# A change to a kernel

A Trainium2 kernel in raw Bass. Each change is traced through the code before it is run; then its result is given, and at the end why.

## The inputs

From the reference program:

~~~python
D_MODEL = 1024
BATCH = 1
SEQ = 2048
DEPTH = 1
N_META = 16
MLA_HEADS = 4
QK_NOPE_DIM = 128
QK_ROPE_DIM = 64
QK_HEAD_DIM = QK_NOPE_DIM + QK_ROPE_DIM
V_HEAD_DIM = 128
Q_LORA_RANK = 256
KV_LORA_RANK = 256
ROPE_THETA = 10000.0
Q_BLOCK = 128
DN_HEADS = 4
DN_HEAD_DIM = 128
DN_WIDTH = DN_HEADS * DN_HEAD_DIM
DN_CONV_WIDTH = 4
DN_CHUNK = 64
MIX_WIDTH = MLA_HEADS * V_HEAD_DIM + DN_WIDTH
IN_COLS = Q_LORA_RANK + KV_LORA_RANK + QK_ROPE_DIM + 3 * DN_WIDTH + DN_WIDTH + 2 * DN_HEADS
D_FF = 2816
FFN_CONV_WIDTH = 3
NORM_EPS = 1e-6
kernel_name = "hymba_mla_gdn_convglu_layer"
_drawn_inputs = setup_inputs
def setup_inputs(seed: int = 0) -> dict:
    key = jax.random.key(seed)
    ks = jax.random.split(key, 26)
    f32 = jnp.float32
    nrm = lambda k, shape, scale: jax.random.normal(k, shape, f32) * scale
    gain = lambda k, shape: 1.0 + 0.02 * jax.random.normal(k, shape, f32)
    Ld = DEPTH
    dt = jnp.exp(jax.random.uniform(ks[14], (Ld, DN_HEADS), f32, math.log(1e-3), math.log(1e-1)))
    return {
        "x": nrm(ks[0], (BATCH, SEQ, D_MODEL), 1.0),
        "meta_tokens": nrm(ks[1], (N_META, D_MODEL), 1.0),
        "attn_norm_w": gain(ks[2], (Ld, D_MODEL)),
        "w_in": nrm(ks[3], (Ld, D_MODEL, IN_COLS), D_MODEL ** -0.5),
        "q_a_norm_w": gain(ks[4], (Ld, Q_LORA_RANK)),
        "w_q_b": nrm(ks[5], (Ld, Q_LORA_RANK, MLA_HEADS * QK_HEAD_DIM), Q_LORA_RANK ** -0.5),
        "kv_a_norm_w": gain(ks[6], (Ld, KV_LORA_RANK)),
        "w_kv_b": nrm(ks[7], (Ld, KV_LORA_RANK, MLA_HEADS * (QK_NOPE_DIM + V_HEAD_DIM)), KV_LORA_RANK ** -0.5),
        "q_norm_w": gain(ks[8], (Ld, QK_HEAD_DIM)),
        "k_norm_w": gain(ks[9], (Ld, QK_HEAD_DIM)),
        "mla_out_norm_w": gain(ks[10], (Ld, V_HEAD_DIM)),
        "dn_conv_w": nrm(ks[11], (Ld, DN_CONV_WIDTH, 3 * DN_WIDTH), DN_CONV_WIDTH ** -0.5),
        "dn_A_log": jnp.log(jax.random.uniform(ks[12], (Ld, DN_HEADS), f32, 1.0, 16.0)),
        "dn_dt_bias": dt + jnp.log(-jnp.expm1(-dt)),
        "dn_out_norm_w": gain(ks[13], (Ld, DN_HEAD_DIM)),
        "w_out": nrm(ks[15], (Ld, MIX_WIDTH, D_MODEL), MIX_WIDTH ** -0.5),
        "ffn_norm_w": gain(ks[16], (Ld, D_MODEL)),
        "w_gate": nrm(ks[17], (Ld, D_MODEL, D_FF), D_MODEL ** -0.5),
        "w_up": nrm(ks[18], (Ld, D_MODEL, D_FF), D_MODEL ** -0.5),
        "ffn_conv_w": nrm(ks[19], (Ld, FFN_CONV_WIDTH, D_FF), FFN_CONV_WIDTH ** -0.5),
        "ffn_conv_b": nrm(ks[20], (Ld, D_FF), 0.01),
        "w_down": nrm(ks[21], (Ld, D_FF, D_MODEL), D_FF ** -0.5),
    }
def setup_inputs(seed=0):
    import zlib
    import numpy as np
    out = dict(_drawn_inputs(seed))
    spreads = {}
    factors = {'q_a_norm_w': 4.972,
     'kv_a_norm_w': 2.909,
     'q_norm_w': 4.541,
     'k_norm_w': 4.69,
     'mla_out_norm_w': 11.256,
     'dn_out_norm_w': 21.721,
     'ffn_norm_w': 4.694,
     'ffn_conv_b': 27.318}
    for name, (base, spread) in spreads.items():
        noise = np.random.default_rng([zlib.crc32(name.encode()), seed]).standard_normal(out[name].shape)
        drawn = base * np.exp(spread * noise) if base else spread * noise
        out[name] = __import__('jax').numpy.asarray(drawn.astype(out[name].dtype))
    for name, factor in factors.items():
        out[name] = (out[name] * factor).astype(out[name].dtype)
    return out
~~~

## The kernel

This version passes the check below. Parts that the changes do not touch are left out, as marked.

~~~python
import collections
from contextlib import ExitStack
import numpy as np
import concourse.bass as bass
from concourse import mybir
F32 = mybir.dt.float32
F32R = mybir.dt.float32r
ALU = mybir.AluOpType
ACT = mybir.ActivationFunctionType
AX = mybir.AxisListType
P = 128
SEQ = 2048
# ... lines 13 to 16 left out
D = 1024
KD = D // P
HEADS = 4
NOPE, ROPE, VD = 128, 64, 128
QK = NOPE + ROPE
HALF = ROPE // 2
LORA = 256
# ... lines 24 to 26 left out
CHUNKS = (DN_PAD + L) // CHUNK
# ... lines 28 to 33 left out
FT = D_FF // P
# ... lines 35 to 61 left out
def steps(eng, n, *parts):
    first, last = min(o for o, _ in parts), max(o for o, _ in parts)
# ... lines 64 to 88 left out
    def sems(self, name, n=2):
        return [self.sem(f"{name}{i}") for i in range(n)]
# ... lines 91 to 100 left out
def stage_project(nc, A, S):
    with ExitStack() as ctx:
# ... lines 103 to 121 left out
        lat_st, first = r.sb("lat_st", [P, 6]), S["q_first"]
# ... lines 123 to 171 left out
        def _(pool):
# ... lines 173 to 192 left out
            for j in range(PAIRS):
                w, to = wd[j % 2], td
# ... lines 195 to 214 left out
        def _(act):
# ... lines 216 to 218 left out
            def front(t):
# ... lines 220 to 226 left out
                act.activation(ss[s][:, 1:2], ss[s][:, 0:1], ACT.Sqrt, bias=eps[:, :],
                               scale=1.0 / D).then_inc(x_root[s], 1)
# ... lines 229 to 330 left out
        def _(pe):
            pe.wait_ge(id_made, 2)
            def turn(t):
# ... lines 334 to 382 left out
def stage_qkv(nc, A, S):
    with ExitStack() as ctx:
# ... lines 385 to 397 left out
        first = S["q_first"]
        def of(t, s):
            return (S["q_lat"][1] if t == 1 else lat[s])[:, :]
        st = [r.sb(f"st{i}", [P, 6]) for i in range(2)]
# ... lines 402 to 434 left out
        turned, qx_ready, kx_ready, stored, v_stored = r.sems("turned"), r.sems("qx_ready"), r.sems("kx_ready"), r.sems("stored"), r.sems("v_stored")
# ... lines 436 to 438 left out
        def _(sp):
# ... lines 440 to 450 left out
            def store(t, s, u):
# ... lines 452 to 454 left out
                for x, to in ((qx, S["qT"]), (kx, S["kT"])):
                    sp.dma_start(to[:, 0:NOPE, cols].rearrange("h d t -> d h t"), x[s][:, 0:4, :]).then_inc(stored[s], 16)
                    for odd in range(2):
                        rows = slice(odd * ROPE, odd * ROPE + ROPE)
                        heads = to.rearrange("(g o) d t -> o g d t", o=2)[odd]
                        sp.dma_start(heads[:, NOPE:QK, cols].rearrange("g d t -> d g t"),
                                     x[s][rows, 4:6, :]).then_inc(stored[s], 16)
# ... lines 462 to 471 left out
            for s in range(2):
                sp.wait_ge(stored[s], 96 * ((TILES + 1 - s) // 2))
# ... lines 474 to 508 left out
        def _(act):
# ... lines 510 to 519 left out
            def latents(t, s, u):
# ... lines 521 to 532 left out
                act.activation(st[s][:, 2:4], st[s][:, 0:2], ACT.Sqrt, bias=eps[:, :],
                               scale=1.0 / LORA).then_inc(lat_root[s], 1)
# ... lines 535 to 562 left out
            def roots(t, s, u):
                act.wait_ge(sums_all[s], u + 1)
                act.activation(hs[s][:, 1, :], hs[s][:, 0, :], ACT.Sqrt, bias=eps[:, :],
                               scale=1.0 / QK).then_inc(roots_made[s], 1)
            def out(t, s, u):
                act.wait_ge(turned[s], u + 1)
                if u:
                    act.wait_ge(stored[s], 96 * u)
# ... lines 571 to 578 left out
        def _(dve):
# ... lines 580 to 583 left out
            def latents(t, s, u):
# ... lines 585 to 587 left out
                dve.reciprocal(st[s][:, 4:6], st[s][:, 2:4]).then_inc(lat_inv[s], 1)
# ... lines 589 to 618 left out
            def scale(t, s, u):
# ... lines 620 to 629 left out
            def out_nope(t, s, u):
                dve.wait_ge(turned[s], u + 1)
                if u:
                    dve.wait_ge(stored[s], 96 * u)
# ... lines 634 to 683 left out
def plain(n, *parts):
    first, last = min(o for o, _ in parts), max(o for o, _ in parts)
    for t in range(-last, n - first):
        for o, part in parts:
            if 0 <= t + o < n:
                part(t + o, (t + o) % 2, (t + o) // 2)
def gates(nc, ctx, A, S, bank, ident, id_made):
    r = Room(nc, ctx, "gt")
    W = NC * 2
# ... lines 693 to 697 left out
    tri, same, only = kqT[:, 0, :], kqT[:, 1, :], [kqT[:, 2 + i, :] for i in range(2)]
    ones = r.sb("ones", [P, 1])
# ... lines 700 to 713 left out
    pA, pB, pC = bank[:, 0:2 * W], bank[:, 2 * W:4 * W], bank[:, 4 * W:4 * W + P]
    pool_step, cleared, masks, loaded = r.sem("pool_step"), r.sem("cleared"), r.sem("masks"), r.sem("loaded")
    chain_v, chain_a = r.sem("chain_v"), r.sem("chain_a")
    sums, turned, stored = r.sem("sums"), r.sem("turned"), r.sem("stored")
    def load(pool):
        assert DN_PAD + N_META == CHUNK
        pool.wait_ge(cleared, 1)
        rows = S["tok"][:, TOKW - 2 * HEADS:TOKW]
        for hh in range(2):
            pool.dma_start(ab[hh * C2:hh * C2 + C2, 1:CHUNKS, :],
                          rows[N_META:L, :].rearrange("(c i) e -> i c e", i=CHUNK)).then_inc(loaded, 16)
            pool.dma_start(ab[hh * C2 + DN_PAD:hh * C2 + C2, 0, :], rows[0:N_META, :]).then_inc(loaded, 16)
        pool.dma_start(bias[:, :], A["dn_dt_bias"][0:1, :].to_broadcast([P, HEADS])).then_inc(loaded, 16)
        pool.dma_start(a_log[:, :], A["dn_A_log"][0:1, :].to_broadcast([P, HEADS])).then_inc(loaded, 16)
    def finished(act):
        act.wait_ge(stored, 16)
    def cleared_made(pool):
        pool.memset(ab[:, :, :], 0.0).then_inc(pool_step, 1)
        pool.wait_ge(pool_step, 1)
        pool.memset(ones[:, :], 1.0).then_inc(cleared, 1)
# ... lines 734 to 752 left out
    def decays(act):
# ... lines 754 to 756 left out
        act.activation(e1[:, :, :], xabs[:, :, :], ACT.Exp, scale=-1.0).then_inc(chain_a, 1)
# ... lines 758 to 766 left out
        for hh in range(2):
            o = act.activation(egl[:, :, :, hh].rearrange("p c g -> p (c g)"), pB[:, hh * W:(hh + 1) * W], ACT.Exp)
        o.then_inc(chain_a, 1)
    def ends(act):
# ... lines 771 to 776 left out
        act.dma_start(S["gcr"], gct).then_inc(stored, 16)
    def vectors(dve):
        n = [0]
        def step(ins, wait=True):
# ... lines 781 to 796 left out
        for hh in range(2):
# ... lines 798 to 801 left out
        for hh in range(2):
            o = dve.memset(g[hh * C2:hh * C2 + 32, 0, :], 0.0)
        step(o)
        for hh in range(2):
# ... lines 806 to 809 left out
        for hh in range(2):
# ... lines 811 to 816 left out
    def products(pe):
# ... lines 818 to 823 left out
        pe.matmul(pB[:, W:2 * W], only[1], gf, start=True, stop=True).then_inc(sums, 1)
    def turn(pe):
# ... lines 826 to 845 left out
        for hh in range(2):
# ... lines 847 to 870 left out
def stage_conv(nc, A, S):
    with ExitStack() as ctx:
# ... lines 873 to 895 left out
        out_act, out_dve, stored, y_stored = r.sem("out_act"), r.sem("out_dve"), r.sem("stored"), [r.sem("y_stored0"), S["cv_y_stored1"]]
# ... lines 897 to 910 left out
        def _(sp):
# ... lines 912 to 922 left out
            def load_delta():
                loaded = S["dn_loaded0"]
                gates_finished(sp)
                sp.wait_ge(stored, 16 * TURNED)
# ... lines 927 to 930 left out
                for hh in range(2):
                    for c in range(2):
                        sp.dma_start(S["dn_kv0"][HALVES[hh], c, :, :], rows[hh, :, c]).then_inc(loaded, 16)
                g_rows = S["gcr"][0:UNITS, :]
                for hh in range(2):
                    sp.dma_start(S["dn_grow0"][HALVES[hh], :, :],
                                 g_rows[:, HALVES[hh]].unsqueeze(0).to_broadcast([C2, UNITS, C2])).then_inc(loaded, 16)
# ... lines 938 to 945 left out
            def store_turned(t, s, u):
                if t < TURNED:
                    sp.wait_ge(out_act, ACT_QUADS * (t + 1))
                    sp.dma_start(S["dtok"][:, t * P:t * P + P].rearrange("(j p) d -> p j d", p=P), ob[:, :, :]).then_inc(stored, 16)
# ... lines 950 to 963 left out
        def _(act):
# ... lines 965 to 989 left out
            def copy(q):
                blocks = QUADS[q][1]
                def run(t, s, u):
                    if t >= TURNED:
                        return
                    if t and q == 0:
                        act.wait_ge(stored, 16 * t)
# ... lines 997 to 1011 left out
        def _(dve):
# ... lines 1013 to 1053 left out
            def out(q):
                blocks = QUADS[q][1]
                def run(t, s, u):
                    if t >= TURNED:
                        return
                    if t and q == 1:
                        dve.wait_ge(stored, 16 * t)
# ... lines 1061 to 1068 left out
        def _(pe):
# ... lines 1070 to 1094 left out
            def turn(q):
                blocks = QUADS[q][1]
                def run(t, s, u):
# ... lines 1098 to 1110 left out
                    for n, j in enumerate(map(int, blocks)):
# ... lines 1112 to 1120 left out
            plain(MT, (0, multiply(0, 0)), (-2, turn(3)), (0, multiply(0, 1)), (-2, turn(4)), (0, multiply(0, 2)),
                  (0, multiply(1, 0)), (-1, turn(0)), (0, multiply(1, 1)), (-1, turn(1)), (0, gates_part(gates_products)),
                  (0, multiply(1, 2)), (0, gates_part(gates_turn)), (-1, turn(2)))
# ... lines 1124 to 1134 left out
DT = -(-CHUNKS // 2)
UNITS = 4
NC = 2 * DT
GLB, NGC, ED, BETA = range(4)
KINDS = 4
C2 = P // 2
HALVES = (slice(0, C2), slice(C2, P))
Q_LOG = -0.5 * float(np.log(P))
def stage_delta(nc, A, S):
    with ExitStack() as ctx:
        r = Room(nc, ctx, "dn")
# ... lines 1146 to 1151 stand in the diff
        kv = [S["dn_kv0"]] + [r.sb(f"kv{i}", [P, 2, 4, P]) for i in range(1, LOADS)]
        grow = [S["dn_grow0"]] + [r.sb(f"grow{i}", [P, UNITS, C2]) for i in range(1, LOADS)]
        gall = [S["dn_gall0"]] + [r.sb(f"gall{i}", [P, UNITS, P]) for i in range(1, LOADS)]
        sqk = r.sb("sqk", [P, UNITS, P])
        sqq = r.sb("sqq", [P, 2, HEADS, C2])
        ss = [r.sb(f"ss{i}", [P, 2 * UNITS]) for i in range(2)]
        lg = [r.sb(f"lg{i}", [P, 2 * UNITS]) for i in range(2)]
        rr = [r.sb(f"rr{i}", [P, 2 * UNITS]) for i in range(2)]
        scs = [r.sb(f"scs{i}", [P, 3, UNITS]) for i in range(2)]
        kscale = [r.sb(f"kscale{i}", [P, UNITS]) for i in range(2)]
        qscale = [r.sb(f"qscale{i}", [P, UNITS]) for i in range(2)]
        offs = [r.sb(f"offs{i}", [P, 2, UNITS, C2]) for i in range(2)]
        dec = r.sb("dec", [P, 2, UNITS, C2])
        egr = r.sb("egr", [P, UNITS, P])
        kbg = [r.sb(f"kbg{i}", [P, UNITS, P]) for i in range(2)]
        vb = [r.sb(f"vb{i}", [P, UNITS, P]) for i in range(2)]
        nn = r.sb("nn", [P, 2, UNITS, C2])
        xx = [r.sb(f"xx{i}", [P, UNITS, 2, C2]) for i in range(2)]
        nt = [r.sb(f"nt{i}", [P, STEPS, UNITS, C2]) for i in range(2)]
        pr = r.sb("pr", [P, UNITS, C2])
        qt = [r.sb(f"qt{i}", [P, UNITS, 2, C2]) for i in range(2)]
        qk = [r.sb(f"qk{i}", [P, UNITS, C2]) for i in range(2)]
        kd = [r.sb(f"kd{i}", [P, UNITS, P]) for i in range(2)]
        wt = [r.sb(f"wt{i}", [P, 2, UNITS, C2]) for i in range(2)]
        uu = [r.sb(f"uu{i}", [P, UNITS, P]) for i in range(2)]
        st = [r.sb(f"st{i}", [P, HEADS, P]) for i in range(2)]
        vn = [r.sb(f"vn{i}", [P, 2, P]) for i in range(2)]
        osb = [r.sb(f"osb{i}", [P, 2, P]) for i in range(2)]
        pK = r.ps("pK", [P, UNITS, 2, C2])
        pB = r.ps("pB", [P, 512])
        pX = [r.ps(f"pX{i}", [P, 512]) for i in range(2)]
        pS = [r.ps(f"pS{i}", [P, 4, P]) for i in range(2)]
        pU = r.ps("pU", [P, UNITS, P])
# ... lines 1185 to 1191 stand in the diff
            r.sems(x) for x in ("small_ready", "kscale_ready", "offs_ready", "dec_strict", "dec_causal", "egr_ready"))
        late_ready, scaled, kk, n_ready, qk_ready = (r.sems(x) for x in ("late_ready", "scaled", "kk", "n_ready", "qk_ready"))
        bt_done, bt_out, x_part, x0_ready, x1_ready, nt_ready = (
# ... lines 1195 to 1202 stand in the diff
            for hh in range(2):
                for c in range(2):
                    queue.dma_start(kv[t % LOADS][HALVES[hh], c, :, :], rows[hh, :, c]).then_inc(loaded[t % LOADS], 16)
        @block.sync
        def _(sp):
            def load(t, s, u):
                if t == 0:
                    return
                if t == 1:
                    sp.wait_ge(S["cv_y_stored1"], 16 * HEADS)
                if t >= LOADS:
                    sp.wait_ge(late_ready[(t - LOADS) % 2], (t - LOADS) // 2 + 1)
# ... lines 1215 to 1219 left out
                for hh in range(2):
                    sp.dma_start(grow[t % LOADS][HALVES[hh], :, :],
                                 g_rows[:, HALVES[hh]].unsqueeze(0).to_broadcast([C2, UNITS, C2])).then_inc(loaded[t % LOADS], 16)
                sp.dma_start(gall[t % LOADS][:, :, :].rearrange("p u n -> p (u n)"),
                             g_rows.rearrange("u n -> (u n)").unsqueeze(0).to_broadcast([P, UNITS * P])).then_inc(loaded[t % LOADS], 16)
            def load_attention(t, s, u):
                if t in (4, 5):
# ... lines 1227 to 1230 left out
                    for half in HALVES:
                        sp.dma_start(f(S["at_qr_lo"][n][half, :]), S["qT"][h, NOPE:QK, cols]).then_inc(S["at_q_loaded"][n], 16)
                if 6 <= t < 6 + AT_GROUPS:
# ... lines 1234 to 1236 left out
                    for half in HALVES:
                        sp.dma_start(S["at_kr_raw"][half, cols], S["kT"][0, NOPE:QK, cols]).then_inc(S["at_loaded"]["kr"][g], 16)
                    sp.dma_start(f(S["at_v"][:, AT_QB * g:AT_QB * g + AT_QB, 1, :]),
                                 S["v"][0, at:at + AT_GW, :].rearrange("(j p) d -> p j d", p=P)).then_inc(S["at_loaded"]["v"][g], 16)
                if t == 6 + AT_GROUPS:
                    for n, name in enumerate(("qT", "kT")):
# ... lines 1243 to 1248 left out
            def store(c):
                def run(t, s, u):
                    sp.wait_ge(o_out[c], t + 1)
                    rows = S["o_dn"][bass.ds(t * P + c * CHUNK, CHUNK), :].rearrange("t (g h d) -> h t g d", h=2, d=P)
                    for hh in range(2):
                        sp.dma_start(rows[hh], osb[c][HALVES[hh], :, :]).then_inc(stored[c], 16)
                return run
            plain(DT, (LOADS, load), (-1, store(0)), (-1, store(1)), (0, load_attention))
            for c in range(2):
                sp.wait_ge(stored[c], 32 * DT)
        @block.gpsimd
        def _(pool):
            pool.memset(st[0][:, :, :], 0.0).then_inc(state_clear, 1)
# ... lines 1262 to 1278 left out
            def late(t, s, u):
                pool.wait_ge(o_out[1], t - 1) if t > 1 else None
# ... lines 1281 to 1285 left out
                pool.tensor_tensor(qt[s][:, :, :, :].rearrange("p (c g) h i -> p c (g h) i", c=2), qT,
                                   egr[:, :, :].rearrange("p (c g) (h i) -> p c (g h) i", c=2, h=2),
                                   ALU.mult).then_inc(late_ready[s], 1)
            def scale(t, s, u):
# ... lines 1290 to 1299 left out
            def start(half, t, s, u, ready):
                pool.tensor_tensor(xx[s][:, :, half, :], nn[:, half, :, :],
                                   level_of[0][:, :].unsqueeze(1).to_broadcast([P, UNITS, C2]), ALU.mult).then_inc(x_part[half], 1)
                pool.wait_ge(x_part[half], t + 1)
                pool.tensor_tensor(xx[s][:, :, half, :], xx[s][:, :, half, :],
                                   ident[:, :].unsqueeze(1).to_broadcast([P, UNITS, C2]), ALU.add).then_inc(ready[s], 1)
# ... lines 1306 to 1318 left out
        def _(act):
            act.preload_act_table_set("natural_log_exp_and_others")
            def square(t, s, u):
# ... lines 1322 to 1324 left out
                act.activation(sqq[:, :, :, :], kqT[t % LOADS][:, HEADS:, :].rearrange("p m (c i) -> p c m i", c=2),
                               ACT.Square).then_inc(squared[s], 1)
            def inverse(t, s, u):
                act.wait_ge(sums[s], u + 1)
                act.wait_ge(late_ready[s], u)
                act.activation(lg[s][:, :], ss[s][:, :], ACT.Ln, bias=eps[:, :]).then_inc(logs[s], 1)
                act.wait_ge(logs[s], u + 1)
                act.activation(rr[s][:, :], lg[s][:, :], ACT.Exp, scale=-0.5).then_inc(roots[s], 1)
            def strict(t, s, u):
# ... lines 1334 to 1338 left out
                for un in range(UNITS):
                    o = act.activation(dec[:, 0, un, :], offs[s][:, 0, un, :], ACT.Exp, bias=scs[s][:, 0, un:un + 1], scale=-1.0)
                o.then_inc(dec_strict[s], 1)
            def causal(t, s, u):
                act.wait_ge(qk_ready[1 - s], u + s)
                for un in range(UNITS):
                    o = act.activation(dec[:, 1, un, :], offs[s][:, 1, un, :], ACT.Exp, bias=scs[s][:, 2, un:un + 1])
                o.then_inc(dec_causal[s], 1)
            def row_decay(t, s, u):
                act.wait_ge(loaded[t % LOADS], 128 * (t // LOADS + 1))
                act.wait_ge(late_ready[1 - s], u + s)
                act.activation(egr[:, :, :], gall[t % LOADS][:, :, :], ACT.Exp, bias=q_log[:, :]).then_inc(egr_ready[s], 1)
            def turned(t, s, u):
# ... lines 1352 to 1354 left out
                act.activation(nn[:, 1, :, :], pB[:, 0:UH].rearrange("p (u n) -> p u n", n=C2), ACT.Copy).then_inc(bt_out[s], 1)
            def level(lv):
                def run(t, s, u):
                    for c in range(2):
                        act.wait_ge(p_done[c], STEPS * t + lv)
                        act.activation(pr[:, 2 * c:2 * c + 2, :], pP[c], ACT.Copy).then_inc(p_out[c], 1)
                return run
            def out(c):
                def run(t, s, u):
                    act.wait_ge(o_done[c], t + 1)
# ... lines 1365 to 1371 stand in the diff
                act.wait_ge(w_done[s], u + 1)
                act.wait_ge(ws[1], t - 1) if t > 1 else None
                for hh in range(2):
                    o = act.activation(wt[s][:, hh, :, :].rearrange("p u n -> p (u n)"),
                                       pS[hh][:, 2:4, :].rearrange("p g n -> p (g n)"), ACT.Copy)
                o.then_inc(w_out[s], 1)
            plain(DT, (0, level(1)), (1, strict), (0, level(2)), (0, level(3)), (-1, out(0)), (0, level(4)), (1, turned),
                  (2, square), (1, causal), (0, level(5)), (1, row_decay), (-1, out(1)), (0, w_part), (2, inverse))
        @block.vector
        def _(dve):
            dve.wait_ge(state_clear, 1)
            def square_sums(t, s, u):
# ... lines 1384 to 1387 left out
                dve.tensor_copy(ss[s][:, UNITS:], pB[:, UH:UH + UNITS]).then_inc(sums[s], 1)
# ... lines 1389 to 1394 left out
            def attention(t, s, u):
                dve.wait_ge(dec_causal[s], u + 1)
                dve.wait_ge(o_done[1], t - 1) if t > 1 else None
                dve.tensor_tensor(qk[s][:, :, :], pK[:, :, 1, :], dec[:, 1, :, :], ALU.mult).then_inc(qk_ready[s], 1)
# ... lines 1399 to 1409 left out
            def u_part(t, s, u):
                dve.wait_ge(u_done[s], 2 * u + 2)
                dve.tensor_copy(uu[s][:, :, :], pU[:, :, :]).then_inc(u_out[s], 1)
            def values(c):
                def run(t, s, u):
                    if c == 0:
                        dve.wait_ge(u_out[s], u + 1)
                    dve.wait_ge(ws[c], t + 1)
                    dve.wait_ge(o_done[c], t)
                    dve.tensor_tensor(vn[c][:, :, :], uu[s][:, 2 * c:2 * c + 2, :], pV, ALU.subtract).then_inc(v_ready[c], 1)
                return run
# ... lines 1421 to 1430 stand in the diff
                            o = dve.scalar_tensor_tensor(
                                out=st[1 - c][:, 2 * gg + hh, :], in0=st[c][:, 2 * gg + hh, :],
                                scalar=egl[:, bass.ds(2 * t + c, 1), gg, hh], in1=pS[hh][:, gg, :],
                                op0=ALU.mult, op1=ALU.add)
                    o.then_inc(s_ready[c], 1)
                return run
            plain(DT, (-1, values(0)), (0, level(1)), (-1, state(0)), (0, level(2)), (1, strict), (0, level(3)),
                  (-1, values(1)), (0, level(4)), (-1, state(1)), (0, level(5)), (2, square_sums), (1, attention), (0, u_part))
        @block.tensor
        def _(pe):
            pe.wait_ge(state_clear, 1)
            def q_norm(t, s, u):
                pe.wait_ge(squared[s], u + 1)
                pe.wait_ge(sums[1 - s], u + s)
                if t >= 1:
# ... lines 1446 to 1453 stand in the diff
                pe.wait_ge(qk_ready[1 - s], u + s)
                for c in range(2):
                    cols = slice(c * CHUNK, c * CHUNK + CHUNK)
                    for gg in range(2):
                        for hh in range(2):
                            m = pe.matmul(pK[HALVES[hh], 2 * c + gg, :, :], kqT[t % LOADS][:, 2 * gg + hh, cols],
                                          kqT[t % LOADS][:, 2 * gg + hh::HEADS, cols], start=True, stop=True)
                m.then_inc(kk[s], 1)
            def turn(t, s, u):
# ... lines 1463 to 1465 left out
                for un in range(UNITS):
                    for rows in HALVES:
                        m = pe.matmul(pB[rows, un * C2:un * C2 + C2], nn[rows, 0, un, :], ident[rows, :], start=True, stop=True)
                m.then_inc(bt_done[s], 1)
            def first(lv):
                def run(t, s, u):
                    if lv == 1:
                        pe.wait_ge(x0_ready[s], u + 1)
                    pe.wait_ge(nt_ready[s], STEPS * u + lv)
                    for c in range(2):
                        pe.wait_ge(x_step[c], STEPS * t + lv - 1)
                        if STEPS * t + lv > 1:
                            pe.wait_ge(p_out[c], STEPS * t + lv - 1)
                        for un in (2 * c, 2 * c + 1):
                            for rows in HALVES:
                                m = pe.matmul(pP[c][rows, un % 2, :], nt[s][rows, lv - 1, un, :], xx[s][rows, un, 0, :],
                                              start=True, stop=True)
                        m.then_inc(p_done[c], 1)
                return run
            def second(lv):
                def run(t, s, u):
                    if lv == 1:
                        pe.wait_ge(x1_ready[s], u + 1)
                    for c in range(2):
                        pe.wait_ge(p_out[c], STEPS * t + lv)
                        for un in (2 * c, 2 * c + 1):
                            if lv < STEPS:
                                for rows in HALVES:
                                    pe.matmul(pQ[c][rows, un % 2, 0, :], xx[s][rows, un, 1, :], pr[rows, un, :], start=True, stop=True)
                            for rows in HALVES:
                                m = pe.matmul(pQ[c][rows, un % 2, 1, :], pr[rows, un, :], xx[s][rows, un, 1, :], start=True, stop=True)
                        m.then_inc(q_done[c], 1)
                return run
            def final(t, s, u):
                pe.wait_ge(scaled[s], u + 1)
                pe.wait_ge(o_out[1], t)
                for c in range(2):
                    pe.wait_ge(x_step[c], STEPS * (t + 1))
                    for un in (2 * c, 2 * c + 1):
                        for rows in HALVES:
                            m = pe.matmul(pU[rows, un, :], xx[s][rows, un, 1, :], vb[s][rows, un, :], start=True, stop=True)
# ... lines 1507 to 1514 stand in the diff
                def run(t, s, u):
                    if c == 0:
                        pe.wait_ge(w_out[s], u + 1)
                        pe.wait_ge(s_ready[1], t)
                        pe.wait_ge(v_ready[1], t)
                    else:
                        pe.wait_ge(s_ready[0], t + 1)
                        pe.wait_ge(v_ready[0], t + 1)
                    for gg in range(2):
                        for hh, rows in enumerate(HALVES):
# ... lines 1525 to 1561 stand in the diff
        r = Room(nc, ctx, "at")
        QB, GW, GROUPS, ORDER, key_part = AT_QB, AT_GW, AT_GROUPS, AT_ORDER, at_key_part
        NG = len(ORDER)
        STEPS = [QB * (g + 1) + 1 for _, g in ORDER]
        SCALE = float(QK) ** -0.5
        NPS, NPT, NPX = 3, 3, 3
        WIDEST = [max(N_META + P * (QB * g + i + 1) for _, g in ORDER[x::2] for i in range(QB)) for x in range(2)]
        def cut(i):
            nb = i + 1
# ... lines 1571 to 1598 left out
        TURN = {x: i for i, x in enumerate([(0, 0)] + [x for n in range(NG) for m in range(STEPS[n]) for x in turns(n, m)]
# ... lines 1600 to 1629 left out
        rows = [[r.sb(f"row{i}_{j}", [P, WIDEST[i] - P * (QB - 1 - j)]) for j in range(QB)] for i in range(2)]
# ... lines 1631 to 1645 left out
        pS = [r.ps(f"pS{i}", [P, 512]) for i in range(NPS)]
        pT = [r.ps(f"pT{i}", [P, QB, P]) for i in range(NPT)]
        pO = [r.ps(f"pO{i}", [P, GW]) for i in range(2)]
# ... lines 1649 to 1656 left out
        o_copied, inverted, o_done, m_stored = (r.sem(x) for x in ("o_copied", "inverted", "o_done", "m_stored"))
        stored = [r.sem("stored0"), S["wo_stored"]]
        block = ctx.enter_context(nc.Block())
        @block.sync
        def _(sp):
            def load_q(n):
# ... lines 1663 to 1668 left out
                for half in HALVES:
                    sp.dma_start(f(qr_lo[s][half, :]), S["qT"][h, NOPE:QK, cols]).then_inc(q_loaded[s], 16)
            def load_part(h, what, g):
# ... lines 1672 to 1684 left out
                else:
                    for half in HALVES:
                        sp.dma_start(kr_raw[half, cols], S["kT"][h, NOPE:QK, cols]).then_inc(loaded[what][g], 16)
# ... lines 1688 to 1700 left out
            sp.wait_ge(stored[0], 16 * (LAST_HEAD // 2 + 1))
            sp.dma_start(first_y[:, 0:DNW], S["o_mla"][0:P, :]).then_inc(S["wo_y_loaded"][0], 16)
            for half, of in ((1, S["o_dn"][DN_PAD + P:DN_PAD + 2 * P, :]), (0, S["o_mla"][P:2 * P, :])):
                sp.dma_start(S["wo_y1"][:, half * HEADS:(half + 1) * HEADS, :], of.rearrange("t (h d) -> t h d", d=P)).then_inc(
                    S["wo_y_loaded"][1], 16)
        @block.gpsimd
        def _(pool):
# ... lines 1708 to 1733 left out
            for n, (h, g) in enumerate(ORDER):
                at = N_META + GW * g
                pool.wait_ge(o_done, n + 1)
                pool.dma_start(S["o_mla"][at:at + GW, h * VD:h * VD + VD].rearrange("(i p) d -> p i d", p=P),
                               o_sb[n % 2][:, :, :]).then_inc(stored[n % 2], 16)
# ... lines 1739 to 1747 left out
            pool.wait_ge(stored[0], 16 * NG // 2)
            pool.wait_ge(m_stored, 16)
        @block.scalar
        def _(act):
# ... lines 1752 to 1777 left out
            def exp(n, i):
# ... lines 1779 to 1781 left out
                row, st = rows[n % 2][i], stat[n % 2]
                act.activation(row[:, 0:w], row[:, 0:w], ACT.Exp, bias=st[:, 0, i:i + 1],
                               accum_out=st[:, 1, i:i + 1]).then_inc(p_ready, 1)
# ... lines 1785 to 1791 left out
            def outputs(n):
                act.wait_ge(pv_done, SB[n + 1])
                if n >= 2:
                    act.wait_ge(t_done, TURN[n - 2, None] + 1)
                act.activation(oT[n % 2][:, :], pO[n % 2][:, :], ACT.Copy).then_inc(o_copied, 1)
# ... lines 1797 to 1801 left out
            def first_gate(i):
# ... lines 1803 to 1807 left out
                act.activation(ez[i], first_z[i], ACT.Exp, scale=-1.0).then_inc(step["z_exp"], 1)
# ... lines 1809 to 1811 left out
            def first_roots():
                act.wait_ge(step["eps_set"], 1)
                act.wait_ge(step["summed"], 1)
                act.activation(out_st[:, 1, :], out_st[:, 0, :], ACT.Ln, bias=eps[:, :], scale=1.0 / P).then_inc(step["log"], 1)
                act.wait_ge(step["log"], 1)
                act.activation(out_st[:, 2, :], out_st[:, 1, :], ACT.Exp, scale=-0.5).then_inc(step["rooted"], 1)
# ... lines 1818 to 1841 left out
            act.activation(om[:, :, :], pO[0][0:N_META, :].rearrange("p (h d) -> p h d", h=HEADS), ACT.Copy).then_inc(meta_act, 1)
# ... lines 1843 to 1862 left out
        def _(dve):
# ... lines 1864 to 1916 left out
            def norm(n):
                dve.wait_ge(t_done, TURN[n, None] + 1)
                dve.wait_ge(inverted, n + 1)
                if n >= 2:
                    dve.wait_ge(stored[n % 2], 16 * (n // 2))
                dve.tensor_tensor(o_sb[n % 2][:, :, :], pT[TURN[n, None] % NPT][:, :, :],
                                  stat[n % 2][:, 2, :].unsqueeze(2).to_broadcast([P, QB, VD]), ALU.mult).then_inc(o_done, 1)
# ... lines 1924 to 1996 left out
        def _(pe):
# ... lines 1998 to 2014 left out
            def turn(n, m):
                x = TURN[n, m]
                if x >= NPT:
                    pe.wait_ge(t_used, x - NPT + 1 - outs_until(x - NPT))
                    if outs_until(x - NPT):
                        pe.wait_ge(o_done, outs_until(x - NPT))
# ... lines 2021 to 2087 left out
    rows = [k_lo[:, i * D:(i + 1) * D] for i in range(2)] + [
        v[:, 4 * i:4 * i + 4, :, :].rearrange("p j x d -> p (j x d)") for i in range(4)]
# ... lines 2090 to 2097 left out
def stage_out(nc, A, S):
    with ExitStack() as ctx:
        r = Room(nc, ctx, "ot")
        NH = 2 * HEADS
# ... lines 2102 to 2106 left out
        T_RING = 3
# ... lines 2108 to 2120 left out
        st = [r.sb(f"st{i}", [P, 3, NH]) for i in range(2)]
# ... lines 2122 to 2126 left out
        U_RING = 6
# ... lines 2128 to 2134 left out
        pU = r.ps("pU", [P, KD, P])
# ... lines 2136 to 2144 left out
        xn_ready, xn_turned, u_out = (r.sems(x) for x in ("xn_ready", "xn_turned", "u_out"))
# ... lines 2146 to 2181 left out
        def _(pool):
# ... lines 2183 to 2208 left out
            def store(t, s, n):
                pool.wait_ge(u_out[s], n + 1)
# ... lines 2211 to 2220 left out
        def _(act):
# ... lines 2222 to 2226 left out
            def opened(t, s, u):
# ... lines 2228 to 2230 left out
                act.activation(ez[s][:, :], z[s][:, :], ACT.Exp, scale=-1.0).then_inc(z_exp[s], 1)
# ... lines 2232 to 2236 left out
            def roots(t, s, u):
                act.wait_ge(summed[s], seen(s, u + 1))
                act.activation(st[s][:, 1, :], st[s][:, 0, :], ACT.Ln, bias=eps[:, :], scale=1.0 / P).then_inc(logs[s], 1)
# ... lines 2240 to 2242 left out
                act.activation(st[s][:, 2, :], st[s][:, 1, :], ACT.Exp, scale=-0.5).then_inc(rooted[s], 1)
# ... lines 2244 to 2253 left out
            def u_part(t, s, n):
# ... lines 2255 to 2260 left out
                act.activation(u[t % U_RING][:, :, :], pU[:, :, :], ACT.Copy).then_inc(u_out[s], 1)
            def norm2(t, s, u):
# ... lines 2263 to 2266 left out
                act.activation(st2[s][:, 1:2], st2[s][:, 0:1], ACT.Ln, bias=eps[:, :], scale=1.0 / D).then_inc(h2_log[s], 1)
# ... lines 2268 to 2283 left out
        def _(dve):
# ... lines 2285 to 2303 left out
            def scale(t, s, u):
# ... lines 2305 to 2313 left out
            def join(t, s, n):
# ... lines 2315 to 2317 left out
                x, v, to = u[(t - 4) % U_RING], u[t % U_RING], t_out[c % T_RING]
# ... lines 2319 to 2354 left out
        def _(pe):
            pe.wait_ge(id_made, 2)
            def turn(t, s, u):
# ... lines 2358 to 2393 left out
GS_ORDER = ("S1", "S2", "S3", "S4", "A11", "A12", "A22")
TD_ORDER = (0, 2, 1, 3)
Down = collections.namedtuple("Down", "loads first_a scalar split_a first_b vector tensor second_split second_count")
def down_parts(nc, ctx, A, S, pM, mem, after, U, bank_out):
# ... lines 2398 to 2428 left out
    def out_place(n):
        _, i, p = outs[n]
        row, col = OUT_CORNER[i]
        first = p // 4 * 1024 + row * 512 + p % 4 * P
        return first, slice(col * N, col * N + N)
    def load_b(sp, b, j):
# ... lines 2435 to 2443 left out
        else:
            ft, half = 2 * j + int(name[1]) - 1, int(name[2]) - 1
# ... lines 2446 to 2463 left out
    def scalar(act):
        def load_y(n):
            first, cols = out_place(n)
# ... lines 2467 to 2469 left out
        def store_y(n):
            first, cols = out_place(n)
# ... lines 2472 to 2598 left out
def stage_gate_up(nc, A, S):
    with ExitStack() as ctx:
# ... lines 2601 to 2604 left out
        HALO = TAPS - 1
# ... lines 2606 to 2622 left out
        GW = P // GROUPS
# ... lines 2624 to 2695 left out
        def _(sp):
# ... lines 2697 to 2719 left out
            def store_g(n):
                sb, j = n // PAIRS, n % PAIRS
                sp.wait_ge(g_made, 4 * (n + 1))
                for row, col, name in G_CORNERS:
                    to = S["gs"][GS_ORDER.index(name), :, 4 * sb:4 * sb + 4, j, :]
                    sp.dma_start(to, acc[:, row, col, :].rearrange("p (t n) -> p t n", n=P)).then_inc(g_stored, 16)
            def store_combined(n):
                sb, j = n // PAIRS, n % PAIRS
                sp.wait_ge(g_combined, 4 * (n + 1))
                for c in range(4):
                    to = S["gs"][GS_ORDER.index(f"S{c + 1}"), :, 4 * sb:4 * sb + 4, j, :]
# ... lines 2731 to 2755 left out
        def _(pool):
# ... lines 2757 to 2774 left out
            def products(n):
# ... lines 2776 to 2799 left out
            def store_last(n):
                sb, j = n // PAIRS, n % PAIRS
                pool.wait_ge(g_made, 4 * (n + 1))
                for row, col, name in G_CORNERS:
                    to = S["gs"][GS_ORDER.index(name), :, 4 * sb:4 * sb + 4, j, :]
# ... lines 2805 to 2808 left out
                for c in range(4):
                    to = S["gs"][GS_ORDER.index(f"S{c + 1}"), :, 4 * sb:4 * sb + 4, j, :]
# ... lines 2811 to 2813 left out
        def _(act):
# ... lines 2815 to 2837 left out
            def before(n):
# ... lines 2839 to 2841 left out
                if halo_set(n):
                    act.wait_ge(halo_done, n + 1)
                    first = bank(2 * n + 1, 0)[:, 2 * P:2 * P + 2 * HALO].rearrange("p (r t) -> p r t", t=HALO)
                else:
                    j = n % PAIRS
                    act.wait_ge(halo_kept, j + 1)
                    first = halo[:, 2 * j:2 * j + 2, :]
                act.activation(gb[:, :, 0:HALO], first, ACT.Copy).then_inc(halo_out, 1)
            def convolve(n, row):
# ... lines 2851 to 2863 left out
                act.activation(acc[:, row, :, :].rearrange("p c n -> p (c n)"), gb[:, row, HALO:], ACT.Identity,
                               bias=taps[:, TAPS * FT + ft:TAPS * FT + ft + 1],
                               scale=taps[:, HALO * FT + ft:HALO * FT + ft + 1]).then_inc(conv_begun[row], 1)
# ... lines 2867 to 3175 left out
    S = {name: nc.dram_tensor(f"scr_{name}", shape, F32, kind="Internal").ap() for name, shape in SCRATCH.items()}
# ... lines 3177 to 3186 left out
~~~

## The check

Each version is built for the chip and then run in the instruction-level simulator with its race detector on. The run must end, and the outputs must be finite and agree with the reference within bounds. A version can fail by a data race, a semaphore race, a deadlock, NaN or inf, wrong values, a read of memory that it has not written, or a refusal by the build. The simulator fills memory that was never written with NaN and refuses most reads of bytes that still belong to an earlier tile.

## Change 1, to the kernel above

~~~diff
--- before.py
+++ after.py
@@ -1146,6 +1146,7 @@
         UH = UNITS * C2
         STEPS = LEVELS - 1
         LOADS = 3
+        QUARTERS = ((0, 0), (1, 1), (0, 1), (1, 0))
         level_of, ident, off, eps, q_log, ones = (S[f"dn_{x}"] for x in ("level", "ident", "off", "eps", "q_log", "ones"))
         sc, egl = S["sc"], S["egl"]
         kqT = [S["dn_kqT0"]] + [r.sb(f"kqT{i}", [P, 2 * HEADS, P]) for i in range(1, LOADS)]
@@ -1185,7 +1186,7 @@
         pW = r.ps("pW", [P, 512])
         pP = [p[:, 0:P].rearrange("p (u n) -> p u n", n=C2) for p in pX]
         pQ = [p[:, P:3 * P].rearrange("p (u x n) -> p u x n", u=2, x=2) for p in pX]
-        pO, pV = pU[:, 0:2, :], pW[:, 0:2 * P].rearrange("p (g n) -> p g n", g=2)
+        pO, pV = [pU[:, 0:2, :], pU[:, 2:4, :]], pW[:, 0:2 * P].rearrange("p (g n) -> p g n", g=2)
         state_clear, loaded = r.sem("state_clear"), [S["dn_loaded0"]] + r.sems("loaded", LOADS - 1)
         squared, qn_done, sums, logs, roots = (r.sems(x) for x in ("squared", "qn_done", "sums", "logs", "roots"))
         small_ready, kscale_ready, offs_ready, dec_strict, dec_causal, egr_ready = (
@@ -1195,8 +1196,8 @@
             r.sems(x) for x in ("bt_done", "bt_out", "x_part", "x0_ready", "x1_ready", "nt_ready"))
         p_done, p_out, q_done, x_step = (r.sems(x) for x in ("p_done", "p_out", "q_done", "x_step"))
         u_done, w_done, u_out, w_out = (r.sems(x) for x in ("u_done", "w_done", "u_out", "w_out"))
-        ws, v_ready, ks, s_ready, o_done, o_out, stored = (
-            r.sems(x) for x in ("ws", "v_ready", "ks", "s_ready", "o_done", "o_out", "stored"))
+        ws, qs, v_ready, ks, s_ready, o_done, o_out, stored = (
+            r.sems(x) for x in ("ws", "qs", "v_ready", "ks", "s_ready", "o_done", "o_out", "stored"))
         block = ctx.enter_context(nc.Block())
         def load_rows(queue, t):
             rows = S["dtok"][t * P:t * P + P, :].rearrange("(c t) (e h d) -> h t c e d", c=2, h=2, d=P)
@@ -1365,7 +1366,7 @@
                     act.wait_ge(stored[c], 32 * t)
                     for gg in range(2):
                         un = 2 * c + gg
-                        o = act.activation(osb[c][:, gg, :], pO[:, gg, :], ACT.Copy, scale=qscale[s][:, un:un + 1])
+                        o = act.activation(osb[c][:, gg, :], pO[c][:, gg, :], ACT.Copy, scale=qscale[s][:, un:un + 1])
                     o.then_inc(o_out[c], 1)
                 return run
             def w_part(t, s, u):
@@ -1421,10 +1422,7 @@
             def state(c):
                 def run(t, s, u):
                     dve.wait_ge(ks[c], t + 1)
-                    if c == 0:
-                        dve.wait_ge(o_done[1], t)
-                    else:
-                        dve.wait_ge(o_done[0], t + 1)
+                    dve.wait_ge(qs[1 - c], t + c)
                     dve.wait_ge(s_ready[1 - c], t + c)
                     for gg in range(2):
                         for hh in range(2):
@@ -1446,8 +1444,8 @@
                     pe.wait_ge(bt_out[1 - s], u + s)
                 for un in range(UNITS):
                     c, gg = un // 2, un % 2
-                    m = pe.matmul(pB[:, UH + un:UH + un + 1], sqq[:, c, 2 * gg:2 * gg + 2, :].rearrange("p h i -> p (h i)"),
-                                  ones[:, :], start=True, stop=True)
+                    for hh, rows in enumerate(HALVES):
+                        m = pe.matmul(pB[rows, UH + un:UH + un + 1], sqq[:, c, 2 * gg + hh, :], ones[:, :], start=True, stop=True)
                 m.then_inc(qn_done[s], 1)
             def products(t, s, u):
                 pe.wait_ge(loaded[t % LOADS], 128 * (t // LOADS + 1))
@@ -1507,8 +1505,9 @@
                     m.then_inc(u_done[s], 1)
                 pe.wait_ge(s_ready[1], t)
                 for un in range(UNITS):
-                    for hh, rows in enumerate(HALVES):
-                        m = pe.matmul(pS[hh][:, 2 + un // 2, un % 2 * C2:un % 2 * C2 + C2], kbg[s][rows, un, :],
+                    for hh, half in QUARTERS:
+                        rows, to = HALVES[hh], HALVES[half]
+                        m = pe.matmul(pS[hh][to, 2 + un // 2, un % 2 * C2:un % 2 * C2 + C2], kbg[s][rows, un, to],
                                       xx[s][rows, un, 1, :], start=True, stop=True)
                 m.then_inc(w_done[s], 1)
             def predict(c):
@@ -1525,37 +1524,39 @@
                             m = pe.matmul(pV[rows, gg, :], wt[s][:, hh, 2 * c + gg, :], st[c][:, 2 * gg + hh, :],
                                           start=True, stop=True)
                     m.then_inc(ws[c], 1)
+                    if c == 0:
+                        pe.wait_ge(late_ready[s], u + 1)
+                        pe.wait_ge(u_out[s], u + 1)
+                    else:
+                        pe.wait_ge(o_out[0], t + 1)
+                    for gg in range(2):
+                        for hh, rows in enumerate(HALVES):
+                            m = pe.matmul(pO[c][rows, gg, :], qt[s][:, 2 * c + gg, hh, :], st[c][:, 2 * gg + hh, :], start=(gg == 0),
+                                          stop=False, skip_group_check=True)
+                    m.then_inc(qs[c], 1)
                 return run
             def update(c):
                 def run(t, s, u):
-                    if c == 0:
-                        pe.wait_ge(late_ready[s], u + 1)
                     pe.wait_ge(v_ready[c], t + 1)
                     pe.wait_ge(s_ready[1 - c], t + c)
                     for gg in range(2):
-                        for hh, rows in enumerate(HALVES):
-                            m = pe.matmul(pS[hh][:, gg, :], kd[s][rows, 2 * c + gg, :], vn[c][rows, gg, :], start=True, stop=True)
+                        for hh, half in QUARTERS:
+                            rows, to = HALVES[hh], HALVES[half]
+                            m = pe.matmul(pS[hh][to, gg, :], kd[s][rows, 2 * c + gg, to], vn[c][rows, gg, :], start=True, stop=True)
                     m.then_inc(ks[c], 1)
                 return run
             def outputs(c):
                 def run(t, s, u):
                     if c == 0:
                         pe.wait_ge(qk_ready[s], u + 1)
-                        pe.wait_ge(o_out[1], t)
-                    else:
-                        pe.wait_ge(o_out[0], t + 1)
                     for gg in range(2):
                         for hh, rows in enumerate(HALVES):
-                            pe.matmul(pO[rows, gg, :], qt[s][:, 2 * c + gg, hh, :], st[c][:, 2 * gg + hh, :], start=(gg == 0), stop=False,
-                                      skip_group_check=True)
-                    for gg in range(2):
-                        for hh, rows in enumerate(HALVES):
-                            m = pe.matmul(pO[rows, gg, :], qk[s][rows, 2 * c + gg, :], vn[c][rows, gg, :], start=False, stop=True,
+                            m = pe.matmul(pO[c][rows, gg, :], qk[s][rows, 2 * c + gg, :], vn[c][rows, gg, :], start=False, stop=True,
                                           skip_group_check=True)
                     m.then_inc(o_done[c], 1)
                 return run
-            plain(DT, (0, first(1)), (-1, predict(0)), (0, second(1)), (0, first(2)), (-1, update(0)), (0, second(2)),
-                  (1, products), (0, first(3)), (-1, outputs(0)), (0, second(3)), (-1, predict(1)), (0, first(4)), (1, turn),
+            plain(DT, (0, first(1)), (-1, predict(0)), (1, products), (0, second(1)), (0, first(2)), (-1, update(0)), (0, second(2)),
+                  (0, first(3)), (-1, outputs(0)), (0, second(3)), (-1, predict(1)), (0, first(4)), (1, turn),
                   (0, second(4)), (-1, update(1)), (0, first(5)), (-1, outputs(1)), (0, second(5)), (2, q_norm), (0, final))
 def stage_attention(nc, A, S):
     with ExitStack() as ctx:
~~~

### Trace

1. The hunks in order.
- `QUARTERS` is added: four (row half, output half) pairs.
- `pO` becomes a list of two halves of the bank of `pU`: units 0:2 and units 2:4.
- A semaphore pair `qs` is added.
- ACT `out(c)` reads `pO[c]`.
- DVE `state(c)` swaps its `o_done` waits for `qs[1 - c] >= t + c`.
- `q_norm` writes `pB` in two 64-row halves.
- The W part of `final` writes `pS[hh][to, ...]` by quarters.
- `predict(c)` gains the products of `qt` with `st[c]` into `pO[c]`, with new waits.
- `update(c)` goes by quarters and loses its `late_ready` wait.
- `outputs(c)` keeps only the `qk` products and loses its `o_out` waits.
- `products(t+1)` moves up behind `predict(0)`.

2. Shapes of the quarters. `kbg[s][rows, un, to]` is 64 partitions by 64 columns, the moving `xx[s][rows, un, 1, :]` is 64 by 64, and the output is 64 partitions from 0 or 64. For hh=0 the halves visited are 0 and 1, and for hh=1 they are 1 and 0, so all four quarters appear. Old output row m came from weight column m; column slice `to` lands on partitions `to`, so the values match. Could two row tiles meet in one bank? Row half 0 writes only `pS[0]` and row half 1 only `pS[1]`, so they use different banks. `update` has the same mapping with `kd` and N = 128. Each of these matmuls has `start=True, stop=True`, so clearing bits in a half costs nothing.

3. `q_norm`. Head 2gg+hh of `sqq[:, c, ...]` is [128, 64], giving output rows 64hh to 64hh+63. The old flattening "(h i)" gave partition 64h+i. These agree, and all 128 rows of columns UH..UH+3 are written before `dve.tensor_copy(ss[s][:, UNITS:], ...)`. `qn_done` rides on the last matmul, and the TensorE page of the Trainium skill states that matmuls complete in program order.

4. Accumulation bits in the `pU` bank (4 x 128 fp32 = 2048 bytes, exactly one bank). `predict(0)`: gg=0, hh=0 has start on rows 0:64, clears their bits over the bank and sets columns 0:128; hh=1 does the same for rows 64:128. gg=1 has start False on cleared bits in columns 128:256, so it overwrites and sets them. Later `outputs(0)` adds with start False on set bits. Does anything between them clear the bank? In PE order come `products` (pK), `second(1)`, `first(2)` (pX), `update(0)` (pS), `second(2)` and `first(3)` (pX): other banks. `predict(1)` clears the bank's bits again, but it stands behind `outputs(0)`, whose group is finished. It then sets 256:384, overwrites 384:512, and `outputs(1)` adds. `final` follows `outputs(1)`, and its matmuls all start afresh.

5. Collisions and overwrites in that bank. Trip t of the PE list runs the t-1 chain and then `final(t)`. For t=1: `predict(0)` of tile 0 writes `pO[0]` while `pU` may still hold U of tile 0. The line `pe.wait_ge(u_out[s], u + 1)` with s=0, u=0 waits for `u_part(0)`, DVE's copy. Tile 7: s=1, u=3, value 4, the fourth copy of slot 1. `outputs(0)` increments `o_done[0]`; ACT then reads `pO[0]`. `predict(1)` would write the same bank, but `pe.wait_ge(o_out[0], t + 1)` comes first. ACT's read of `pO[1]` for tile t-1 meets `final(t)`, which has `pe.wait_ge(o_out[1], t)`. `predict(0)` of tile t is behind that same `final(t)`. Every reader of the bank is fenced by whole bank.

6. State buffers. `state(0)` at tile t writes `st[1]`, last read on PE by `predict(1)` of t-1 in both its `pV` and `pO` products. `qs[1] >= t` covers both, since the increment is on the later matmul. `state(1)` writes `st[0]`, read by `predict(0)` of t; `qs[0] >= t+1` fits. `outputs` no longer touches `st`, so dropping `o_done` leaves no reader open there. Tile 0: `qs[1] >= 0` is immediate, and `st[1]` has no earlier reader.

Did other hazards ride on the removed `o_done`? `vn[c]` is rewritten by `values(c)`, which has its own `o_done[c] >= t`, and `update(c)` lies before that on PE. `qk[s]` is rewritten by `attention`, with `o_done[1] >= t-1`. Both remain.

7. New reads in `predict`. `qt[s]` comes from Pool's `late`, and `late_ready[s] >= u+1` stands before the first read; `predict(1)` follows in PE order. `kd`, formerly behind the same wait in `update(0)`, is still behind it, because `update(0)` comes after `predict(0)`. Reuse of `qt`: `late(t)` waits `o_out[1] >= t-1`, thus for tile t-2's output, which implies both of its `predict` calls. `st[c]` itself is covered by the existing `s_ready` waits.

8. Is there a cycle through `late_ready` moving before `second(1)(t)`? ACT's `row_decay(t)` stands in its trip t-1 and waits `late_ready` for tile t-1; only after it can ACT do `level(1)(t)`, whose `p_out` `second(1)(t)` needs. So the passing order already required late(t-1) without `second(1)(t)` or anything behind it, including the old place of `products(t+1)`. Pool's own order is left out, but this bound does not need it. For the last chain, t=DT, no level work or products run, so `predict(0)` and `update(0)` are neighbours apart from ws, which `late` does not print a wait on.

9. `u_out` of t-1: `u_part(t-1)` ends DVE's trip t-1, behind `attention(t)` (kk(t) from PE trip t-1, and `o_done[1] >= t-1` from PE trip t-1) and `square_sums(t+1)` (`q_norm` of PE trip t-1). Nothing from PE trip t is needed.

10. `predict(1)` waiting `o_out[0]`: ACT's list up to `out(0)(t-1)` is level(1), strict(t+1), level(2), level(3). `second(3)(t)`, just ahead on PE, already needs level(3)'s `p_out`. `out(0)` then needs `o_done[0]`, already issued on PE, and `stored[0] >= 32(t-1)`, an older store. SP ahead of that store waits only for late(t-1) among the printed lines; some attention-load lines are hidden. `state(0)(t-1)` needs `ks[0]` and `qs[1]` from the previous tile, so `s_ready[0]` arrives as well. `state(1)` needs `qs[0]` of its own tile, long issued.

11. `products(t+1)` moved up. It writes `pK`, read by DVE in `strict(t)` and `attention(t)`, both in DVE trip t-1. Its wait `qk_ready[1 - s] >= u + s`, for t+1=1: `qk_ready[0] >= 1`, and for t+1=2: `qk_ready[1] >= 1`, is `attention(t)`. The load of kqT(t+1) was issued at SP trip t-2 after late(t-2), so the wait on `loaded` resolves. The slot is not refilled before `late(t+1)`. Moving it up makes `kk` earlier for DVE `strict(t+1)`, which adds no dependency.

12. Space and names: no SBUF or PSUM is added, and two semaphores join about eighty visible ones; the total across the kernel cannot be formed against the 256 on the core, of which some are reserved. All printed uses of `pO` in this stage are indexed. `pO[c][rows, gg, :]` is [64, 128], with the stationary `qt[s][:, 2c+gg, hh, :]` [128, 64] and the moving `st[c][:, head, :]` [128, 128]: legal.

13. Weighing: no fault has appeared. The riskiest new access is `predict(0)` starting a group in the bank that holds U, closed by `pe.wait_ge(u_out[s], u + 1)`, with `pe.wait_ge(o_out[0], t + 1)` as its companion for the second half. The remaining doubt lies in hidden Pool and SP lines. The forecast is that the version should pass.

Verdict before the run: it passes the check (chance of passing: 90 in 100).

### Result

The version passed the check. It also gave the right result on a Trainium2 chip.

## Why change 1 passed

A near version failed with a data race:

~~~text
PsumBankConflict: PSUM bank conflict (core 0): DVE READ(dn_pW) and the earlier PE WRITE(dn_pW) both use PSUM bank 7, partitions 0-31, and nothing orders them: the earlier instruction is PE instruction #4209 and engine DVE is only synchronized with PE instructions through #4206.
Prior Instruction I-10631 :  PE Matmult out=[dt.float32@dn_pW_set+384:[[512, 64], [1, 128]]] in=[dt.float32@dn_st1_set+256:[[512, 128], [1, 128]], dt.float32@dn_qt0_set+384:[[512, 128], [1, 64]]] start_tensor_calc=False stop_tensor_calc=False tile_size=(128, 64) tile_position=(0, 0) 
[cut]
~~~

From that version to this one:

~~~diff
--- before.py
+++ after.py
@@ -1187,6 +1187,5 @@
         pP = [p[:, 0:P].rearrange("p (u n) -> p u n", n=C2) for p in pX]
         pQ = [p[:, P:3 * P].rearrange("p (u x n) -> p u x n", u=2, x=2) for p in pX]
-        pV, pO1 = (pW[:, i * 2 * P:(i + 1) * 2 * P].rearrange("p (g n) -> p g n", g=2) for i in range(2))
-        pO = [pU[:, 0:2, :], pO1]
+        pO, pV = [pU[:, 0:2, :], pU[:, 2:4, :]], pW[:, 0:2 * P].rearrange("p (g n) -> p g n", g=2)
         state_clear, loaded = r.sem("state_clear"), [S["dn_loaded0"]] + r.sems("loaded", LOADS - 1)
         squared, qn_done, sums, logs, roots = (r.sems(x) for x in ("squared", "qn_done", "sums", "logs", "roots"))
@@ -1498,5 +1497,5 @@
             def final(t, s, u):
                 pe.wait_ge(scaled[s], u + 1)
-                pe.wait_ge(o_out[0], t)
+                pe.wait_ge(o_out[1], t)
                 for c in range(2):
                     pe.wait_ge(x_step[c], STEPS * (t + 1))
@@ -1529,5 +1528,6 @@
                         pe.wait_ge(late_ready[s], u + 1)
                         pe.wait_ge(u_out[s], u + 1)
-                    pe.wait_ge(o_out[c], t)
+                    else:
+                        pe.wait_ge(o_out[0], t + 1)
                     for gg in range(2):
                         for hh, rows in enumerate(HALVES):
~~~

The easiest place to break is a PSUM bank written by `predict` while another engine reads it. `values(c)` on DVE starts once `ws[c]` is raised, and PE goes straight on to the `qt` products. Here `pV` is `pW[:, 0:2 * P]` and both parts of `pO` lie in `pU`, so that read and those writes use different banks.

The near version put `pO1` at columns 256 to 511 of `pW`, beside `pV`. Its message names a PE write at `dn_pW_set+384` with `dn_st1` and `dn_qt0`: the gg=1, hh=0 product of `predict(1)`. DVE was synchronized only through #4206, likely the matmul carrying `ws[1]`; #4209 is the third product after it. The DVE read is likely `values(1)`. Disjoint columns do not help: the PSUM page of the Trainium skill makes the hazard one of bank and quadrant.

Moving `pO[1]` into `pU` creates other neighbours. ACT's read of `pO[0]` is fenced by `pe.wait_ge(o_out[0], t + 1)`, its read of `pO[1]` by `pe.wait_ge(o_out[1], t)` in `final`, and DVE's copy of U by `pe.wait_ge(u_out[s], u + 1)`. Removing any of these waits is not run.

The trace in hindsight. Step 5 decided it: it fenced each reader of the `pU` bank. It did not ask about DVE's read of `pV`, the near version's fault; the new placement of `pO` settles that.

Step 10 is false where it says SP "waits only for late(t-1) among the printed lines". The store itself has `sp.wait_ge(o_out[c], t + 1)`, and `store(1)` of tile t-3, ahead of it, waits for `o_out[1] >= t-2`. Both concern earlier tiles, so no cycle follows.

Steps 8 and 10 left Pool's order and some SP lines open; the pass shows no deadlock there. Step 12 left the semaphore total open, and the build accepted it.

To carry over. When a PSUM result is moved or its matmuls are issued earlier, list every tensor in the destination bank and check that each other engine's read of that bank and quadrant is ordered against the write, either awaited before it or itself waiting for it, even where the columns are disjoint.
